# A second form of the pre-layer norm, with prompt and sample columns modulated separately and fewer passes per row block

A Trainium2 kernel in Tile, reviewed for correctness before it was run.

## The reference

~~~python
import jax, jax.numpy as jnp
from jax import lax
import numpy as np
D_MODEL = 1024
BATCH = 1
SEQ = 512
DEPTH = 2
DEC_BATCH = 8
DEC_SEQ = 8
PAST_LEN = 4096
PAGE_SIZE = 128
F32 = jnp.float32
EPS = 1e-6
N_EVEN = (DEPTH + 1) // 2
N_ODD = DEPTH // 2
D_FF = 2816
GLA_H = 4
GLA_DK = D_MODEL // 16
GLA_DV = D_MODEL // 8
GLA_LOWRANK = 16
GLA_TAU = 16.0
GLA_CHUNK = 64
GLA_QK_W = GLA_H * GLA_DK
GLA_V_W = GLA_H * GLA_DV
GMLP_G = 4
GMLP_DG = D_MODEL // 8
GMLP_W = GMLP_G * GMLP_DG
GMLP_CHUNK = 128
AB_SPLITS = (GLA_QK_W, 2 * GLA_QK_W, 2 * GLA_QK_W + GLA_V_W, 2 * GLA_QK_W + 2 * GLA_V_W,
             2 * GLA_QK_W + 2 * GLA_V_W + GLA_LOWRANK, 2 * GLA_QK_W + 2 * GLA_V_W + GLA_LOWRANK + GMLP_W)
AB_IN = 2 * GLA_QK_W + 2 * GLA_V_W + GLA_LOWRANK + 2 * GMLP_W
AB_MIX = GLA_V_W + GMLP_W
ML_INNER = 2 * D_MODEL
ML_H = 4
ML_DH = ML_INNER // ML_H
ML_CONV = 4
ML_BLOCK = 4
ML_NB = ML_INNER // ML_BLOCK
ML_CHUNK = 128
kernel_name = 'hybrid_gla_gmlp_mlstm_macaron_step'
def _rms_norm(x, g):
    xf = x.astype(F32)
    y = xf * lax.rsqrt(jnp.mean(xf * xf, axis=-1, keepdims=True) + EPS)
    return (y * g.astype(F32)).astype(x.dtype)
def _head_layer_norm(x, g):
    xf = x.astype(F32)
    mu = jnp.mean(xf, axis=-1, keepdims=True)
    xc = xf - mu
    var = jnp.mean(xc * xc, axis=-1, keepdims=True)
    return (xc * lax.rsqrt(var + EPS) * g.astype(F32)).astype(x.dtype)
def _modulate(x, shift, scale):
    return x * (1.0 + scale[:, None, :]) + shift[:, None, :]
def _swiglu(x, w_gate, w_up, w_down):
    return (jax.nn.silu(x @ w_gate) * (x @ w_up)) @ w_down
def _to_chunks(a, L):
    B, H, T = a.shape[:3]
    return jnp.moveaxis(a.reshape(B, H, T // L, L, *a.shape[3:]), 2, 0)
def _from_chunks(a):
    a = jnp.moveaxis(a, 0, 2)
    B, H, NC, L = a.shape[:4]
    return a.reshape(B, H, NC * L, *a.shape[4:])
def _gla_chunk(S, inp):
    q, k, v, log_a = inp
    L = q.shape[2]
    causal = jnp.tril(jnp.ones((L, L), dtype=bool))
    b = jnp.cumsum(log_a.astype(F32), axis=2)
    rel = jnp.where(causal[:, :, None], b[:, :, :, None, :] - b[:, :, None, :, :], -jnp.inf)
    scores = jnp.einsum('bhtd,bhsd,bhtsd->bhts', q, k, jnp.exp(rel))
    o = jnp.einsum('bhts,bhsv->bhtv', scores, v) + jnp.einsum('bhtd,bhdv->bhtv', q * jnp.exp(b), S)
    b_last = b[:, :, -1:, :]
    S_new = jnp.exp(b_last)[:, :, 0, :, None] * S + jnp.einsum('bhsd,bhsv->bhdv', k * jnp.exp(b_last - b), v)
    return S_new.astype(S.dtype), o
def _gla_scan(S, q, k, v, log_a):
    T = q.shape[2]
    L = GLA_CHUNK if T % GLA_CHUNK == 0 else T
    S, o = lax.scan(_gla_chunk, S, (_to_chunks(q, L), _to_chunks(k, L), _to_chunks(v, L), _to_chunks(log_a, L)))
    return S, _from_chunks(o)
def _spatial_gate(u, vb, ws, bs):
    B, T = vb.shape[:2]
    L = GMLP_CHUNK if T % GMLP_CHUNK == 0 else T
    w = jnp.tril(ws[:, :L, :L])
    vc = vb.reshape(B, T // L, L, GMLP_G, GMLP_DG)
    z = jnp.einsum('gts,bnsgc->bntgc', w, vc) + bs[:, :L].T[None, None, :, :, None]
    return u * z.reshape(B, T, GMLP_G, GMLP_DG)
def _ab_mixer(h, S, w_in, w_a2, b_a, g_norm, v_norm, ws, bs, w_out):
    B, T, _ = h.shape
    q, k, vg, g, a_lr, u, vb = jnp.split(h @ w_in, AB_SPLITS, axis=-1)
    log_a = jax.nn.log_sigmoid((a_lr @ w_a2 + b_a).astype(F32)) / GLA_TAU
    def heads(a, d):
        return a.reshape(B, T, GLA_H, d).transpose(0, 2, 1, 3)
    S_new, o = _gla_scan(S, heads(q, GLA_DK) * GLA_DK ** -0.5, heads(k, GLA_DK), heads(vg, GLA_DV), heads(log_a, GLA_DK))
    o = _rms_norm(o.transpose(0, 2, 1, 3).astype(h.dtype), g_norm).reshape(B, T, GLA_V_W) * jax.nn.silu(g)
    vb = _rms_norm(vb.reshape(B, T, GMLP_G, GMLP_DG), v_norm)
    yb = _spatial_gate(u.reshape(B, T, GMLP_G, GMLP_DG), vb, ws, bs).reshape(B, T, GMLP_W)
    out = jnp.concatenate([o, yb], axis=-1) @ w_out
    return out, S_new, vb.reshape(B, T, GMLP_W)
def _mlstm_chunk(carry, inp):
    C, n, m = carry
    q, k, v, ig, lf = inp
    L = q.shape[2]
    causal = jnp.tril(jnp.ones((L, L), dtype=bool))
    F = jnp.cumsum(lf.astype(F32), axis=-1)
    igf = ig.astype(F32)
    mf = m.astype(F32)
    log_d = jnp.where(causal, F[..., :, None] - F[..., None, :] + igf[..., None, :], -jnp.inf)
    log_inter = F + mf[..., None]
    m_t = jnp.maximum(log_inter, jnp.max(log_d, axis=-1))
    d = jnp.exp(log_d - m_t[..., None])
    w_inter = jnp.exp(log_inter - m_t)
    s = jnp.einsum('bhtd,bhsd->bhts', q, k) * d
    num = jnp.einsum('bhts,bhsv->bhtv', s, v) + w_inter[..., None] * jnp.einsum('bhvd,bhtd->bhtv', C, q)
    den = jnp.sum(s, axis=-1) + w_inter * jnp.einsum('bhd,bhtd->bht', n, q)
    h = num / jnp.maximum(jnp.abs(den), jnp.exp(-m_t))[..., None]
    m_new = m_t[..., -1]
    w_rows = jnp.exp(F[..., -1:] - F + igf - m_new[..., None])
    decay_prev = jnp.exp(F[..., -1] + mf - m_new)
    C_new = decay_prev[..., None, None] * C + jnp.einsum('bhsv,bhsd->bhvd', v * w_rows[..., None], k)
    n_new = decay_prev[..., None] * n + jnp.einsum('bhs,bhsd->bhd', w_rows, k)
    return (C_new.astype(C.dtype), n_new.astype(n.dtype), m_new.astype(m.dtype)), h
def _mlstm_scan(C, n, m, q, k, v, ig, lf):
    T = q.shape[2]
    L = ML_CHUNK if T % ML_CHUNK == 0 else T
    (C, n, m), h = lax.scan(_mlstm_chunk, (C, n, m),
                            (_to_chunks(q, L), _to_chunks(k, L), _to_chunks(v, L), _to_chunks(ig, L), _to_chunks(lf, L)))
    return C, n, m, _from_chunks(h)
def _blockdiag(x, w):
    B, T, _ = x.shape
    return jnp.einsum('btni,nio->btno', x.reshape(B, T, ML_NB, ML_BLOCK), w).reshape(B, T, ML_INNER)
def _mlstm_mixer(h, C, n, m, conv_buf, w_in, conv_w, conv_b, wq, wk, wv, w_gates, b_gates, g_norm, skip, w_out):
    B, T, _ = h.shape
    xm, z = jnp.split(h @ w_in, 2, axis=-1)
    x_ext = jnp.concatenate([conv_buf.astype(xm.dtype), xm], axis=1)
    new_buf = x_ext[:, T:]
    xc = jax.nn.silu(sum(x_ext[:, j:j + T] * conv_w[j] for j in range(ML_CONV)) + conv_b)
    q = _blockdiag(xc, wq)
    k = _blockdiag(xc, wk)
    v = _blockdiag(xm, wv)
    gates = (jnp.concatenate([q, k, v], axis=-1) @ w_gates + b_gates).astype(F32)
    ig = gates[..., :ML_H].transpose(0, 2, 1)
    lf = jax.nn.log_sigmoid(gates[..., ML_H:]).transpose(0, 2, 1)
    def heads(a):
        return a.reshape(B, T, ML_H, ML_DH).transpose(0, 2, 1, 3)
    C, n, m, hh = _mlstm_scan(C, n, m, heads(q), heads(k) * ML_DH ** -0.5, heads(v), ig, lf)
    hh = hh.transpose(0, 2, 1, 3).astype(h.dtype)
    hn = _head_layer_norm(hh, g_norm.reshape(ML_H, ML_DH)).reshape(B, T, ML_INNER)
    out = (hn + skip * xc) * jax.nn.silu(z)
    return out @ w_out, C, n, m, new_buf
def _trunk(x, c, gla_S, ml_C, ml_n, ml_m, ml_conv, W):
    s_out, v_out, c_out, n_out, m_out, conv_out = [], [], [], [], [], []
    cs = jax.nn.silu(c)
    for l in range(DEPTH):
        mod = cs @ W['ada_w'][l] + W['ada_b'][l]
        sh1, sc1, g1, sh2, sc2, g2, sh3, sc3, g3 = jnp.split(mod, 9, axis=-1)
        h = _modulate(_rms_norm(x, W['ffn_norm'][l, 0]), sh1, sc1)
        x = x + 0.5 * g1[:, None, :] * _swiglu(h, W['ffn_w_gate'][l, 0], W['ffn_w_up'][l, 0], W['ffn_w_down'][l, 0])
        h = _modulate(_rms_norm(x, W['mix_norm'][l]), sh2, sc2)
        if l % 2 == 0:
            e = l // 2
            mix, s_new, v_rows = _ab_mixer(h, gla_S[e], W['ab_w_in'][e], W['gla_w_a2'][e], W['gla_b_a'][e],
                                           W['gla_norm'][e], W['gmlp_norm'][e], W['gmlp_ws'][e], W['gmlp_bs'][e],
                                           W['ab_w_out'][e])
            s_out.append(s_new)
            v_out.append(v_rows)
        else:
            o = l // 2
            mix, C_new, n_new, m_new, buf_new = _mlstm_mixer(
                h, ml_C[o], ml_n[o], ml_m[o], ml_conv[o], W['ml_w_in'][o], W['ml_conv_w'][o], W['ml_conv_b'][o],
                W['ml_wq'][o], W['ml_wk'][o], W['ml_wv'][o], W['ml_w_gates'][o], W['ml_b_gates'][o],
                W['ml_norm'][o], W['ml_skip'][o], W['ml_w_out'][o])
            c_out.append(C_new)
            n_out.append(n_new)
            m_out.append(m_new)
            conv_out.append(buf_new)
        x = x + g2[:, None, :] * mix
        h = _modulate(_rms_norm(x, W['ffn_norm'][l, 1]), sh3, sc3)
        x = x + 0.5 * g3[:, None, :] * _swiglu(h, W['ffn_w_gate'][l, 1], W['ffn_w_up'][l, 1], W['ffn_w_down'][l, 1])
    shf, scf = jnp.split(cs @ W['final_ada_w'] + W['final_ada_b'], 2, axis=-1)
    y = _modulate(_rms_norm(x, W['final_norm']), shf, scf)
    return (y, jnp.stack(s_out), jnp.stack(v_out), jnp.stack(c_out), jnp.stack(n_out), jnp.stack(m_out),
            jnp.stack(conv_out))
def setup_inputs(seed: int = 0) -> dict:
    key = jax.random.key(seed)
    ks = iter(jax.random.split(key, 48))
    D = D_MODEL
    def nrm(shape, scale):
        return jax.random.normal(next(ks), shape, F32) * scale
    def gain(shape):
        return 1.0 + nrm(shape, 0.02)
    inp = {}
    inp['x_prompt'] = nrm((BATCH, SEQ, D), 1.0)
    inp['x_sample'] = nrm((DEC_BATCH, DEC_SEQ, D), 1.0)
    inp['c_prompt'] = nrm((BATCH, D), 1.0)
    inp['c_sample'] = nrm((DEC_BATCH, D), 1.0)
    inp['state_gla_S'] = nrm((N_EVEN, DEC_BATCH, GLA_H, GLA_DK, GLA_DV), GLA_DK ** -0.5)
    inp['state_mlstm_C'] = nrm((N_ODD, DEC_BATCH, ML_H, ML_DH, ML_DH), ML_DH ** -0.5)
    inp['state_mlstm_n'] = nrm((N_ODD, DEC_BATCH, ML_H, ML_DH), ML_DH ** -0.5)
    inp['state_mlstm_m'] = nrm((N_ODD, DEC_BATCH, ML_H), 1.0)
    inp['state_mlstm_conv'] = nrm((N_ODD, DEC_BATCH, ML_CONV - 1, ML_INNER), 1.0)
    inp['ada_w'] = nrm((DEPTH, D, 9 * D), 0.5 * D ** -0.5)
    inp['ada_b'] = nrm((DEPTH, 9 * D), 0.02)
    inp['ffn_norm'] = gain((DEPTH, 2, D))
    inp['ffn_w_gate'] = nrm((DEPTH, 2, D, D_FF), D ** -0.5)
    inp['ffn_w_up'] = nrm((DEPTH, 2, D, D_FF), D ** -0.5)
    inp['ffn_w_down'] = nrm((DEPTH, 2, D_FF, D), D_FF ** -0.5)
    inp['mix_norm'] = gain((DEPTH, D))
    inp['ab_w_in'] = nrm((N_EVEN, D, AB_IN), D ** -0.5)
    inp['gla_w_a2'] = nrm((N_EVEN, GLA_LOWRANK, GLA_QK_W), GLA_LOWRANK ** -0.5)
    inp['gla_b_a'] = nrm((N_EVEN, GLA_QK_W), 0.02)
    inp['gla_norm'] = gain((N_EVEN, GLA_DV))
    inp['gmlp_norm'] = gain((N_EVEN, GMLP_DG))
    inp['gmlp_ws'] = nrm((N_EVEN, GMLP_G, GMLP_CHUNK, GMLP_CHUNK), GMLP_CHUNK ** -0.5)
    inp['gmlp_bs'] = gain((N_EVEN, GMLP_G, GMLP_CHUNK))
    inp['ab_w_out'] = nrm((N_EVEN, AB_MIX, D), AB_MIX ** -0.5)
    inp['ml_w_in'] = nrm((N_ODD, D, 2 * ML_INNER), D ** -0.5)
    inp['ml_conv_w'] = nrm((N_ODD, ML_CONV, ML_INNER), ML_CONV ** -0.5)
    inp['ml_conv_b'] = nrm((N_ODD, ML_INNER), 0.02)
    inp['ml_wq'] = nrm((N_ODD, ML_NB, ML_BLOCK, ML_BLOCK), ML_BLOCK ** -0.5)
    inp['ml_wk'] = nrm((N_ODD, ML_NB, ML_BLOCK, ML_BLOCK), ML_BLOCK ** -0.5)
    inp['ml_wv'] = nrm((N_ODD, ML_NB, ML_BLOCK, ML_BLOCK), ML_BLOCK ** -0.5)
    inp['ml_w_gates'] = nrm((N_ODD, 3 * ML_INNER, 2 * ML_H), (3 * ML_INNER) ** -0.5)
    inp['ml_b_gates'] = jnp.concatenate(
        [nrm((N_ODD, ML_H), 0.1), jnp.linspace(3.0, 6.0, ML_H, dtype=F32)[None, :] + nrm((N_ODD, ML_H), 0.1)], axis=-1)
    inp['ml_norm'] = gain((N_ODD, ML_INNER))
    inp['ml_skip'] = gain((N_ODD, ML_INNER))
    inp['ml_w_out'] = nrm((N_ODD, ML_INNER, D), ML_INNER ** -0.5)
    inp['final_norm'] = gain((D,))
    inp['final_ada_w'] = nrm((D, 2 * D), 0.5 * D ** -0.5)
    inp['final_ada_b'] = nrm((2 * D,), 0.02)
    return inp
def reference(x_prompt, x_sample, c_prompt, c_sample, state_gla_S, state_mlstm_C, state_mlstm_n, state_mlstm_m,
              state_mlstm_conv, ada_w, ada_b, ffn_norm, ffn_w_gate, ffn_w_up, ffn_w_down, mix_norm, ab_w_in,
              gla_w_a2, gla_b_a, gla_norm, gmlp_norm, gmlp_ws, gmlp_bs, ab_w_out, ml_w_in, ml_conv_w, ml_conv_b,
              ml_wq, ml_wk, ml_wv, ml_w_gates, ml_b_gates, ml_norm, ml_skip, ml_w_out, final_norm, final_ada_w,
              final_ada_b):
    W = {'ada_w': ada_w, 'ada_b': ada_b, 'ffn_norm': ffn_norm, 'ffn_w_gate': ffn_w_gate, 'ffn_w_up': ffn_w_up,
         'ffn_w_down': ffn_w_down, 'mix_norm': mix_norm, 'ab_w_in': ab_w_in, 'gla_w_a2': gla_w_a2,
         'gla_b_a': gla_b_a, 'gla_norm': gla_norm, 'gmlp_norm': gmlp_norm, 'gmlp_ws': gmlp_ws,
         'gmlp_bs': gmlp_bs, 'ab_w_out': ab_w_out, 'ml_w_in': ml_w_in, 'ml_conv_w': ml_conv_w,
         'ml_conv_b': ml_conv_b, 'ml_wq': ml_wq, 'ml_wk': ml_wk, 'ml_wv': ml_wv, 'ml_w_gates': ml_w_gates,
         'ml_b_gates': ml_b_gates, 'ml_norm': ml_norm, 'ml_skip': ml_skip, 'ml_w_out': ml_w_out,
         'final_norm': final_norm, 'final_ada_w': final_ada_w, 'final_ada_b': final_ada_b}
    dt = x_prompt.dtype
    B = x_prompt.shape[0]
    z_gla = jnp.zeros((N_EVEN, B, GLA_H, GLA_DK, GLA_DV), dt)
    z_C = jnp.zeros((N_ODD, B, ML_H, ML_DH, ML_DH), dt)
    z_n = jnp.zeros((N_ODD, B, ML_H, ML_DH), dt)
    z_m = jnp.zeros((N_ODD, B, ML_H), dt)
    z_conv = jnp.zeros((N_ODD, B, ML_CONV - 1, ML_INNER), dt)
    y_p, s_p, _, c_p, n_p, m_p, cv_p = _trunk(x_prompt, c_prompt, z_gla, z_C, z_n, z_m, z_conv, W)
    y_s, s_s, v_s, c_s, n_s, m_s, cv_s = _trunk(x_sample, c_sample, state_gla_S, state_mlstm_C, state_mlstm_n,
                                                state_mlstm_m, state_mlstm_conv, W)
    return (y_p, y_s, s_p, s_s, v_s, c_p, c_s, n_p, n_s, m_p, m_s, cv_p, cv_s)
_first_inputs = setup_inputs
def setup_inputs(seed=0):
    import zlib
    import numpy as np
    out = dict(_first_inputs(seed))
    spreads = {}
    factors = {'ffn_norm': 8.0,
     'gla_b_a': 6.041,
     'gla_norm': 194.618,
     'gmlp_norm': 25.557,
     'gmlp_bs': 46.569,
     'ml_norm': 200.0,
     'ml_skip': 200.0,
     'final_norm': 7.46,
     'final_ada_b': 2.811}
    for name, (base, spread) in spreads.items():
        noise = np.random.default_rng([zlib.crc32(name.encode()), seed]).standard_normal(out[name].shape)
        drawn = base * np.exp(spread * noise) if base else spread * noise
        out[name] = __import__('jax').numpy.asarray(drawn.astype(out[name].dtype))
    for name, factor in factors.items():
        out[name] = (out[name] * factor).astype(out[name].dtype)
    return out
_narrow_inputs = setup_inputs
def setup_inputs(seed=0):
    out = dict(_narrow_inputs(seed))
    wider = {'gmlp_norm': 3.34, 'gmlp_bs': 5.16, 'ml_norm': 4.66, 'ml_skip': 7.03}
    for name, times in wider.items():
        mean = out[name].mean()
        out[name] = (mean + times * (out[name] - mean)).astype(out[name].dtype)
    return out
_drawn_inputs = setup_inputs
def setup_inputs(seed=0):
    import zlib
    import numpy as np
    out = dict(_drawn_inputs(seed))
    spreads = {}
    factors = {}
    for name, (base, spread) in spreads.items():
        noise = np.random.default_rng([zlib.crc32(name.encode()), seed]).standard_normal(out[name].shape)
        drawn = base * np.exp(spread * noise) if base else spread * noise
        out[name] = __import__('jax').numpy.asarray(drawn.astype(out[name].dtype))
    for name, factor in factors.items():
        out[name] = (out[name] * factor).astype(out[name].dtype)
    return out
~~~

## The kernel before

This version passed the check below.

Parts that the change does not touch are left out, as marked.

~~~python
from contextlib import ExitStack
import numpy as np
import concourse.bass as bass
import concourse.tile as tile
from concourse import mybir
F32 = mybir.dt.float32
F32R = mybir.dt.float32r
AF = mybir.ActivationFunctionType
ALU = mybir.AluOpType
AX = mybir.AxisListType
PSUM = bass.MemoryType.PSUM
P = 128
D = 1024
KD = 8
TP = 512
NS = 8
LS = 8
TS = NS * LS
T = TP + TS
HT = T // 2
KS = list(range(8))
NC = 1 + NS
FF = 2816
MH = 4
MB = 16
NF = FF // P
FGROUPS = [8, 7, 7]
EPS = 1e-6
# ... lines 29 to 80 left out
ML = {"cw": (16, 4), "cb": (16,), "gbi": (1,), "gbf": (1,), "m0": (8,), "gn": (16,), "skip": (16,), "nT": (4, 4, 8),
      "tri": (128,), "neg": (32,), "sel": (4,), "lok": (1,), "lov": (1,), "one": (1,)}
MW = {"wg": (3, 16, 4, 8), "wb": (3, 16, 4), "hist": (16, 8, 3), "seli": (128,), "self": (128,)}
# ... lines 84 to 94 left out
class Trunk:
    def __init__(self, ctx, tc, ins, outs):
        self.tc, self.nc, self.ins, self.outs = tc, tc.nc, ins, outs
        pool = lambda name, bufs=1, **kw: ctx.enter_context(tc.tile_pool(name=name, bufs=bufs, **kw))
# ... lines 99 to 105 left out
        self.x = c.tile([P, KD, T], F32, name="x")
        self.sh = c.tile([P, 7, KD, NC], F32, name="sh")
        self.am = c.tile([P, 7, KD, NC], F32, name="am")
        self.gm = c.tile([P, 6, KD, NC], F32, name="gm")
        self.adab = c.tile([P, 160], F32, name="adab")
        self.gn = c.tile([P, 7, KD], F32, name="gn")
        self.ones = c.tile([P, P], F32, name="ones")
        self.ident = c.tile([P, P], F32, name="ident")
        self.eps = c.tile([P, 1], F32, name="eps")
        self.cs = c.tile([P, KD, 32], F32, name="cs")
# ... lines 116 to 130 left out
    def w_load(self, upto):
        while self.n_load < min(upto, len(self.units)):
            off, n = self.units[self.n_load]
            t = self.wp.tile([P, 1024], F32, name="wraw", tag="wraw", bufs=3)
# ... lines 135 to 137 left out
    def w_split(self, upto):
        nc = self.nc
        while self.n_split < min(upto, len(self.pieces)):
# ... lines 141 to 143 left out
            hi = self.wp.tile([P, 512], F32R, name="whi", tag="whi", bufs=4)
            lo = self.wp.tile([P, 512], F32R, name="wlo", tag="wlo", bufs=4)
            nc.scalar.copy(hi[:, :n], raw)
            nc.vector.tensor_tensor(out=lo[:, :n], in0=raw, in1=hi[:, :n].bitcast(F32), op=ALU.subtract)
            self.split[self.n_split] = (hi, lo)
            self.n_split += 1
# ... lines 150 to 152 left out
    def piece(self):
# ... lines 154 to 156 left out
        return self.split.pop(i)
    def tile3(self, ps, wh, wl, xh, xl, start, stop):
        mm = self.nc.tensor.matmul
        c = self.cut
        parts = [(slice(512 - c, 512), slice(0, c)), (slice(512, 512 + T - c), slice(c, T))]
        for j, (w, xx) in enumerate(((wh, xh), (wh, xl), (wl, xh))):
            for o, t in parts[::-1] if self.there and j == 1 else parts:
                mm(ps[:w.shape[1], o], w, xx[:, t], start=start and j == 0, stop=stop and j == 2)
    def psum(self):
        return self.psd.tile([P, 1024], F32, name="psd", tag="psd")
    def cols(self, ps):
        return ps[:, 512 - self.cut:512 - self.cut + T]
    def dense_gen(self, xs, order, evac):
        ps = self.psum()
        n = len(order)
        for j in range(n):
            if j % 4 == 0:
                wh, wl = self.piece()
            c = slice(j % 4 * P, j % 4 * P + P)
            k = order[j]
            self.tile3(ps, wh[:, c], wl[:, c], xs[0][k], xs[1][k], j == 0, j == n - 1)
# ... lines 178 to 186 left out
    def pair_gen(self, xs, order):
        ps = [self.psum() for _ in range(2)]
        for j in range(len(order)):
            if j % 4 == 0:
                ws = [self.piece(), self.piece()]
            c = slice(j % 4 * P, j % 4 * P + P)
            for (wh, wl), p in zip(ws, ps):
                self.tile3(p, wh[:, c], wl[:, c], xs[0][order[j]], xs[1][order[j]], j == 0, j == len(order) - 1)
# ... lines 195 to 197 left out
    def ada_dma(self, upto):
        while self.ada_load < min(upto, 80):
            t = self.adap.tile([P, 2048], F32, name="adaw", tag="adaw")
# ... lines 201 to 203 left out
    def ada_gen(self):
        nc = self.nc
        for g in range(10):
            ps = self.psa.tile([P, 512], F32, name="psa", tag="psa")
# ... lines 208 to 215 left out
            sb = self.adas.tile([P, 512], F32, name="adasb", tag="adasb", bufs=1)
            nc.vector.tensor_copy(sb, ps)
            yield
            pt = self.psa.tile([P, 4, 4, 32], F32, name="psa", tag="psa")
# ... lines 220 to 222 left out
            mod = self.adas.tile([P, 16, NC], F32, name="mod", tag="mod", bufs=1)
            mv = mod.rearrange("p (j c) r -> p c j r", c=4)
            bv = self.adab[:, b0:b0 + 16].rearrange("p (j c) -> p c j", c=4)
            for cc in range(4):
                nc.vector.tensor_tensor(out=mv[:, cc], in0=pt[:, cc, :, :NC], in1=bv[:, cc].unsqueeze(2).to_broadcast([P, 4, NC]), op=ALU.add)
            for s in range(2):
                self.mod_post(g * 2 + s, mod[:, s * 8:s * 8 + 8, :])
            self.ada_done = g + 1
            yield
    def mod_post(self, blk, m):
# ... lines 233 to 235 left out
        if w % 3 == 0:
            nc.vector.tensor_copy(self.sh[:, s], m)
        elif w % 3 == 1:
            nc.vector.scalar_tensor_tensor(out=self.am[:, s], in0=m, scalar=1.0,
                                           in1=self.gn[:, s, :].unsqueeze(2).to_broadcast([P, KD, NC]), op0=ALU.add, op1=ALU.mult)
        else:
            nc.vector.tensor_scalar(out=self.gm[:, s], in0=m, scalar1=1.0 if w == 5 else 0.5, scalar2=None, op0=ALU.mult)
    def fill(self, n):
        for _ in range(n):
            if next(self.ada, 0) == 0:
                return
            self.ada_step += 1
    def fill_mm(self, n):
        while n and self.ada_step % 10 < 8:
            self.fill(1)
            n -= 1
    def ada_to(self, g):
        while self.ada_done < g:
            self.fill(1)
    def log_exp(self):
        self.nc.scalar.preload_act_table_set("natural_log_exp_and_others")
    def rsqrt(self, out, in_, scale, tmp):
        self.nc.scalar.activation(tmp, in_, AF.Ln, bias=self.eps[:tmp.shape[0]], scale=scale)
        self.nc.scalar.activation(out, tmp, AF.Exp, scale=-0.5)
    def sumsq(self, k, ss):
        nc = self.nc
        if k == 0:
            self.sqa = self.work.tile([P, T], F32, name="sqa", tag="sqa", bufs=1)
        sq = self.work.tile([P, T], F32, name="sq", tag="sq") if k else self.sqa
        nc.scalar.activation(sq, self.x[:, k, :], AF.Square)
        if 0 < k < KD - 1:
            nc.vector.tensor_tensor(out=self.sqa, in0=self.sqa, in1=sq, op=ALU.add)
        if k >= KD - 2:
            src = self.sqa if k == KD - 2 else sq
            for a in range(2):
                nc.tensor.matmul(ss[a][:, :HT], self.ones, src[:, a * HT:(a + 1) * HT], start=k == KD - 2, stop=k == KD - 1)
    def ps1(self):
        return self.psc.tile([P, 512], F32, name="psc", tag="psc")
    def ss_tiles(self):
        return [self.ps1() for _ in range(2)]
    def norm(self, s, ss, hook=None, mid=None):
        with self.tc.tile_pool(name=f"norm{s}", bufs=1, reuse_waits="tile") as pool:
            self.norm_in(pool, s, ss, hook, mid)
    def norm_in(self, pool, s, ss, hook, mid):
        nc = self.nc
        tt = nc.vector.tensor_tensor
        self.adas = pool
        rstd = self.rstd(pool, ss)
        am, sh = self.am[:, s], self.sh[:, s]
        bc = lambda v, k: v[:, k, 1:].unsqueeze(2).to_broadcast([P, NS, LS])
        def scaled(k):
            y = pool.tile([P, T], F32, name="yn", tag="yn", bufs=4)
            eng = nc.vector if k in (0, 1, 4) else nc.gpsimd
            eng.tensor_tensor(out=y, in0=self.x[:, k, :], in1=rstd, op=ALU.mult)
            return y
        def lo(k, y):
            tt(out=self.xl[:, k, :], in0=y, in1=self.xh[:, k, :].bitcast(F32), op=ALU.subtract)
        ys = [scaled(k) for k in range(3)]
        if mid is not None:
            mid()
        for k in range(KD):
            y = ys[k]
            ysm = y[:, TP:].rearrange("p (b t) -> p b t", b=NS)
            nc.scalar.activation(y[:, :TP], y[:, :TP], AF.Identity, bias=sh[:, k, 0:1], scale=am[:, k, 0:1])
            tt(out=ysm, in0=ysm, in1=bc(am, k), op=ALU.mult)
            tt(out=ysm, in0=ysm, in1=bc(sh, k), op=ALU.add)
            nc.scalar.copy(self.xh[:, k, :], y)
            if k:
                lo(k - 1, ys[k - 1])
            if hook is not None:
                hook(k, y)
            if k + 3 < KD:
                ys.append(scaled(k + 3))
        lo(KD - 1, ys[KD - 1])
    def rstd(self, pool, ss):
        rstd = pool.tile([P, T], F32, name="rstd")
        for a in range(2):
            self.nc.scalar.activation(rstd[:, a * HT:(a + 1) * HT], ss[a][:, :HT], AF.Ln, bias=self.eps, scale=1.0 / D)
        self.nc.scalar.activation(rstd, rstd, AF.Exp, scale=-0.5)
        return rstd
    def final(self, s, ss):
        nc = self.nc
        am, sh = self.am[:, s], self.sh[:, s]
        with self.phase("fin") as pool:
            y = pool.tile([P, KD, TP], F32, name="y")
            ys = pool.tile([P, KD, TS], F32, name="ys")
            rstd = self.rstd(pool, ss)
            sm = ys.rearrange("p k (b t) -> p k b t", b=NS)
            bc = lambda v: v[:, :, 1:].unsqueeze(3).to_broadcast([P, KD, NS, LS])
            gt = nc.gpsimd.tensor_tensor
            gt(out=ys, in0=self.x[:, :, TP:], in1=rstd[:, TP:].unsqueeze(1).to_broadcast([P, KD, TS]), op=ALU.mult)
            gt(out=sm, in0=sm, in1=bc(am), op=ALU.mult)
            gt(out=sm, in0=sm, in1=bc(sh), op=ALU.add)
            for k in range(KD):
                nc.vector.tensor_tensor(out=y[:, k], in0=self.x[:, k, :TP], in1=rstd[:, :TP], op=ALU.mult)
                nc.scalar.activation(y[:, k], y[:, k], AF.Identity, bias=sh[:, k, 0:1], scale=am[:, k, 0:1])
                nc.sync.dma_start(self.outs["yp"][k], y[:, k])
                if k == 4:
                    nc.sync.dma_start(self.outs["ys"], ys)
    def hilo(self, y, hi, lo):
        self.nc.scalar.copy(hi, y)
        self.nc.vector.tensor_tensor(out=lo, in0=y, in1=hi.bitcast(F32), op=ALU.subtract)
    def x_add(self, m, ps, g):
        nc = self.nc
        x = self.x[:, m, :]
        xp = x[:, :TP]
        nc.vector.scalar_tensor_tensor(out=xp, in0=ps[:, :TP], scalar=g[:, m, 0:1], in1=xp, op0=ALU.mult, op1=ALU.add)
        t = self.work.tile([P, TS], F32, name="xs", tag="xs")
        nc.vector.tensor_tensor(out=t.rearrange("p (b t) -> p b t", b=NS), in0=ps[:, TP:].rearrange("p (b t) -> p b t", b=NS),
                                in1=g[:, m, 1:].unsqueeze(2).to_broadcast([P, NS, LS]), op=ALU.mult)
        nc.vector.tensor_tensor(out=x[:, TP:], in0=x[:, TP:], in1=t, op=ALU.add)
    def ada_pool(self, ctx, name, bufs, stop):
        self.adap = ctx.enter_context(self.tc.tile_pool(name=name, bufs=bufs, reuse_waits="tile"))
        self.adas = self.adap
        self.ada_ahead, self.ada_stop = bufs - 1, stop
    def first_norm(self, ss):
        self.norm(0, ss, hook=lambda k, y: self.w_split(4 if k else 0), mid=self.first_rows)
    def first_rows(self):
        self.fill(1)
        self.w_split(2)
# ... lines 356 to 360 left out
    def ffn(self, l, i, ss, fills, gap):
# ... lines 362 to 364 left out
        if s:
            self.norm(s, ss, mid=self.split_next)
        else:
            self.first_norm(ss)
        with ExitStack() as ctx:
# ... lines 370 to 374 left out
            for gi, n in enumerate(FGROUPS):
                hh = [hp.tile([P, T], F32R, name=f"hh{j}", tag=f"hh{j}") for j in range(n)]
                hl = [hp.tile([P, T], F32R, name=f"hl{j}", tag=f"hl{j}") for j in range(n)]
                self.there = gi == 0 or left > 0
                for j in range(n):
                    if gi == 0 and j == 0:
                        pg, pu = self.dense_pair(xs, KS)
                        if self.ada_step % 10 == 8:
# ... lines 383 to 387 left out
                    sg = hp.tile([P, T], F32, name="sg", tag="sg", bufs=2)
# ... lines 389 to 394 left out
                    h = hp.tile([P, T], F32, name="h", tag="h", bufs=2)
                    nc.vector.tensor_tensor(out=h, in0=sg, in1=pu, op=ALU.mult)
                    self.hilo(h, hh[j], hl[j])
                    if gi or j:
                        n_fill = min(left, 1)
                        self.fill(n_fill)
                        left -= n_fill
                self.there = False
                last = gi == len(FGROUPS) - 1
                if last:
                    self.log_exp()
                    ss = self.ss_tiles()
                for m in range(KD):
                    ps = self.dense((hh, hl), range(n))
                    if last and m:
                        self.sumsq(m - 1, ss)
                    self.x_add(m, ps, self.gm[:, s])
                    if last and not fills:
                        self.ada_dma(min(self.ada_load + 1, self.ada_stop))
                f0 += n
# ... lines 415 to 417 left out
    def xk(self):
        return [self.xh[:, k, :] for k in range(KD)], [self.xl[:, k, :] for k in range(KD)]
    def finish(self, ss):
        self.fill_mm(1)
        self.sumsq(KD - 1, ss)
        self.fill_mm(7)
    def pump(self, n):
        while n and self.queue:
            try:
                next(self.queue[0])
# ... lines 428 to 430 left out
    def pump_until(self, ready):
        while not ready():
            self.pump(1)
    def drive(self, gen):
        for n in gen:
            self.pump(n or 0)
    def tokens(self, i):
        return slice(i * P, min((i + 1) * P, T))
    def rows_gen(self, evac):
        mm = self.nc.tensor.matmul
        acc = [self.psd.tile([P, 2, 512], F32, name="psd", tag="psd") for _ in range(2)]
        ps = [acc[i // 2][:, i % 2, :] for i in range(4)] + [self.ps1()[:TS]]
        for k in range(KD):
            wh, wl = self.piece()
            for j, (w, xx) in enumerate(((wh, self.xh), (wh, self.xl), (wl, self.xh))):
                for i in range(5):
                    mm(ps[i], xx[:, k, self.tokens(i)], w, start=k == 0 and j == 0, stop=k == KD - 1 and j == 2)
                if k < KD - 1 or j < 2:
                    yield
# ... lines 450 to 452 left out
    def mixer0(self, ss):
# ... lines 454 to 457 left out
        with ExitStack() as ctx:
            pool = lambda name: self.tc.tile_pool(name=name, bufs=1, reuse_waits="tile")
            c = ctx.enter_context(pool("m0c"))
            z = c.tile([P, 4, T], F32, name="z")
            lh = c.tile([P, 5, 256], F32R, name="lh")
            ll = c.tile([P, 5, 256], F32R, name="ll")
            vr = c.tile([P, 9, P], F32R, name="vr")
            vrs = c.tile([TS, 5, TS], F32R, name="vrs")
            v = c.tile([P, 5, 512], F32, name="v")
            qk = c.tile([P, 2, 2, T], F32, name="qk")
            sg = c.tile([P, 4, T], F32, name="sg")
            def ev_v(i, ps):
                (nc.scalar.copy if i % 2 else nc.vector.tensor_copy)(v[:ps.shape[0], i], ps)
            def ev_q(b, w):
                def evac(ps):
                    act(qk[:, b, w], ps, AF.Copy, scale=1.0 if w else 0.125)
                    done.add((b, w))
                return evac
# ... lines 476 to 483 left out
            o = c.tile([P, 4, T], F32, name="o")
# ... lines 485 to 490 left out
            pair = self.pair_gen(xs, [4, 5, 6, 7, 0, 1, 2, 3])
            def split(src, k0, n):
                for k in range(n):
                    self.hilo(src[:, k], xs[0][k0 + k], xs[1][k0 + k])
                yield
            def proj(n):
# ... lines 497 to 500 left out
            def core(w2):
                qm = w2.tile([P, NS, 2, LS], F32, name="qm")
# ... lines 503 to 510 left out
            with pool("m0g") as w2:
# ... lines 512 to 514 left out
                for _ in self.gla_post(o, sg, gln, (2, 3)):
                    next(rest, None)
                for k in range(2, 4):
                    self.hilo(o[:, k], xs[0][k], xs[1][k])
        with ExitStack() as ctx:
            ctx.enter_context(self.phase("m0s")).tile([P, 6, T], F32, name="spare")
# ... lines 521 to 524 left out
    def gla_gates(self, w2, ss, z, lh, ll, vr, vrs, sg):
# ... lines 526 to 537 left out
        vb = w2.tile([P, 5, 512], F32, name="vb")
        def ev_vb(i, ps):
            (nc.scalar.copy if i % 2 else nc.vector.tensor_copy)(vb[:ps.shape[0], i], ps)
        rows = self.rows_gen(ev_vb)
        def hook(k, y):
            for a in range(2):
                mm(pal[a][32 * (k % 4):32 * (k % 4) + 32, :HT], self.walr[:, k, :], y[:, a * HT:(a + 1) * HT], start=k < 4, stop=k >= 4)
            if k:
                for _ in range(3):
                    next(rows)
        self.norm(1, ss, hook)
        al = w2.tile([P, T], F32, name="al")
        for a in range(2):
            nc.scalar.copy(al[:, a * HT:(a + 1) * HT], pal[a][:, :HT])
        for _ in rows:
            pass
# ... lines 554 to 563 left out
        s4 = w2.tile([P, 5, 4], F32, name="s4")
        r4 = w2.tile([P, 5, 4], F32, name="r4")
# ... lines 566 to 568 left out
        for i in range(5):
# ... lines 570 to 572 left out
            la = w2.tile([P, 256], F32, name="la", tag="la", bufs=2)
            az = w2.tile([P, 256], F32, name="az", tag="az", bufs=2)
            sq = self.work.tile([P, T], F32, name="sq", tag="sq")[:n, :512]
# ... lines 576 to 578 left out
            act(az[:n], la[:n], AF.Abs)
            act(az[:n], az[:n], AF.Exp, scale=-1.0)
            act(az[:n], az[:n], AF.Ln, bias=1.0)
            nc.vector.scalar_tensor_tensor(out=la[:n], in0=la[:n], scalar=0.0, in1=az[:n], op0=ALU.min, op1=ALU.subtract)
            nc.scalar.copy(lh[:n, i], la[:n])
            tt(out=ll[:n, i], in0=la[:n], in1=lh[:n, i].bitcast(F32), op=ALU.subtract)
            yield 4
        self.rsqrt(r4, s4, 1.0 / P, r4)
        yield 4
        def gate(i):
# ... lines 589 to 594 left out
            else:
                for g in range(4):
                    tt(out=z[:, g, TP:].rearrange("p (b t) -> p b t", b=NS), in0=pz[:, g, :TS].rearrange("p (b t) -> p b t", b=NS),
                       in1=bs[:, g, :LS].unsqueeze(1).to_broadcast([P, NS, LS]), op=ALU.add)
        for i in range(5):
            n = rows_n(i)
            vi = g4(vb[:n, i])
            tt(out=vi, in0=vi, in1=r4[:n, i].unsqueeze(2).to_broadcast([n, 4, P]), op=ALU.mult)
            nc.gpsimd.tensor_tensor(out=vi, in0=vi, in1=vn[:n].unsqueeze(1).to_broadcast([n, 4, P]), op=ALU.mult)
            if i == 4:
                nc.scalar.dma_start(self.outs["gv"], vb[:n, i])
# ... lines 606 to 610 left out
    def gla_post(self, o, sg, gln, heads):
        nc = self.nc
        tt, act, mm = nc.vector.tensor_tensor, nc.scalar.activation, nc.tensor.matmul
        sqs = [self.work.tile([P, T], F32, name="sq", tag="sq") for _ in heads]
# ... lines 615 to 617 left out
        for h, sq in zip(heads, sqs):
# ... lines 619 to 621 left out
            for a in range(2):
                act(sq[:, a * HT:(a + 1) * HT], ps[a][:, :HT], AF.Ln, bias=self.eps, scale=1.0 / P)
            act(sq, sq, AF.Exp, scale=-0.5)
            nc.vector.scalar_tensor_tensor(out=o[:, h], in0=o[:, h], scalar=gln, in1=sg[:, h], op0=ALU.mult, op1=ALU.mult)
            tt(out=o[:, h], in0=o[:, h], in1=sq, op=ALU.mult)
# ... lines 627 to 638 left out
    def load(self, pool, name, shape, dtype=F32, eng=None):
        t = pool.tile(shape, dtype, name=name)
        (eng or self.nc.sync).dma_start(t, self.ins[name])
        return t
    def gla(self, c, w2, lh, ll, vr, vrs, masks, bmask, qk, v, o, qm, ready, half):
        nc = self.nc
        tt, act, mm = nc.vector.tensor_tensor, nc.scalar.activation, nc.tensor.matmul
        sts = [c.tile([P, P], F32, name=f"glst{b}") for b in range(2)]
        combos = [(i, b) for b in range(2) for i in (4, 0, 1, 2, 3)]
        def state(b):
            s0 = w2.tile([P, NS, P], F32, name="s0", tag="s0")
            nc.sync.dma_start(s0, self.ins["glaS"][b])
            return s0
        def expo(i, b):
            n, nl = (P, 9) if i < 4 else (TS, 5)
            vv = (vr if i < 4 else vrs).rearrange("s l t -> s (l t)")
            e = w2.tile([P, 9, P], F32, name="e", tag="e")
            e = e if i < 4 else e.rearrange("p l t -> p (l t)")[:, :nl * n].rearrange("p (l t) -> p l t", l=nl)
            ef = e.rearrange("p l t -> p (l t)")
            for j in range(0, n * nl, 384):
                m = min(384, n * nl - j)
                ps = self.ps1()
                mm(ps[:, :m], lh[:n, i, b * P:(b + 1) * P], vv[:, j:j + m], start=True, stop=False)
                mm(ps[:, :m], ll[:n, i, b * P:(b + 1) * P], vv[:, j:j + m], start=False, stop=True)
                act(ef[:, j:j + m], ps[:, :m], AF.Exp)
            tok = self.tokens(i)
            ke = w2.tile([P, 8, P], F32, name="ke", tag="ke", bufs=2)
            qe = w2.tile([P, 8, P], F32, name="qe", tag="qe", bufs=2)
            tt(out=ke[:, :nl - 1, :n], in0=e[:, 1:nl], in1=qk[:, b, 1, tok].unsqueeze(1).to_broadcast([P, nl - 1, n]), op=ALU.mult)
            nc.gpsimd.tensor_tensor(out=qe[:, :nl - 1, :n], in0=e[:, :nl - 1], in1=qk[:, b, 0, tok].unsqueeze(1).to_broadcast([P, nl - 1, n]), op=ALU.mult)
            d = w2.tile([P, NS], F32, name="dec", tag="dec", bufs=3)
            if i < 4:
# ... lines 671 to 674 left out
        def scores(i, b, hh, ke, qe):
            n, lv = (P, range(7)) if i < 4 else (TS, range(4, 7))
            rows = slice(64 * hh, 64 * hh + 64)
            ps = [self.ps1().rearrange("p (l t) -> p l t", l=4) for _ in range((len(lv) + 4) // 4)]
            at = lambda j: ps[j // 4][:n, j % 4, :n]
# ... lines 680 to 683 left out
            s = w2.tile([P, P], F32, name="sc", tag="sc", bufs=4)
# ... lines 685 to 690 left out
        def out(i, b, s0, sc, ke, qe, dec):
            st = sts[b]
            n, nl = (P, 7) if i < 4 else (TS, 3)
            rows = [slice(64 * hh, 64 * hh + 64) for hh in range(2)]
            if i == 4:
                for hh in range(2):
                    nc.gpsimd.tensor_copy(qm[rows[hh], :, hh], qe[rows[hh], 0, :TS].rearrange("p (b t) -> p b t", b=NS))
                po = self.ps1()[:, :P].rearrange("p (b h t) -> p b h t", b=NS, h=2)
                for hh in range(2):
                    h = 2 * b + hh
                    mm(po[:, :, hh], v[:, i, h * P:(h + 1) * P], sc[hh][:, :n], start=hh == 0, stop=False)
                for s in range(NS):
                    mm(po[:, s], s0[:, s], qm[:, s].rearrange("p h t -> p (h t)"), start=False, stop=s == NS - 1)
                for hh in range(2):
                    nc.scalar.copy(o[:, 2 * b + hh, TP:].rearrange("p (b t) -> p b t", b=NS), po[:, :, hh])
                yield 1
            else:
                for hh in range(2):
# ... lines 709 to 711 left out
                    if i:
                        mm(po[:, :n], st[rows[hh]], qe[rows[hh], 0, :n], start=False, stop=True)
                    nc.scalar.copy(o[:, h, self.tokens(i)], po[:, :n])
            pk = self.ps1()
            nc.tensor.transpose(pk[:n, :P], ke[:, nl, :n], self.ident)
            kt = w2.tile([P, P], F32, name="kt", tag="kt", bufs=2)
            nc.scalar.copy(kt[:n], pk[:n, :P])
            yield 1
            if i < 4:
# ... lines 721 to 730 left out
                return
            tt(out=s0, in0=s0, in1=dec.unsqueeze(2).to_broadcast([P, NS, P]), op=ALU.mult)
            pd = self.ss_tiles()
            for hh in range(2):
                h = 2 * b + hh
                for x in range(2):
                    vm = w2.tile([TS, 512], F32, name="vm", tag="vm", bufs=2)
                    nc.gpsimd.tensor_tensor(out=vm.rearrange("p (b v) -> p b v", b=4), in0=v[:TS, i, h * P:(h + 1) * P].unsqueeze(1).to_broadcast([TS, 4, P]),
                                            in1=bmask[:, 4 * x:4 * x + 4].unsqueeze(2).to_broadcast([TS, 4, P]), op=ALU.mult)
                    yield 1
                    mm(pd[x][64 * hh:64 * hh + 64, :], kt[:TS, 64 * hh:64 * hh + 64], vm, start=True, stop=True)
# ... lines 742 to 765 left out
    def start(self):
        nc = self.nc
        ins = self.ins
        ct = self.work.tile([P, T], F32, name="sq", tag="sq")[:, :KD * NC].rearrange("p (k r) -> p k r", k=KD)
# ... lines 770 to 775 left out
        with ExitStack() as ctx:
            ctx.enter_context(self.phase("spare0")).tile([P, 6, T], F32, name="spare")
# ... lines 778 to 790 left out
    def phase(self, name):
        return self.tc.tile_pool(name=name, bufs=1, reuse_waits="tile")
    def operands(self, ctx, name):
        pool = ctx.enter_context(self.phase(name))
        self.xh = pool.tile([P, KD, T], F32R, name="xh")
        self.xl = pool.tile([P, KD, T], F32R, name="xl")
        return pool
    def mixer1(self, ss):
        nc = self.nc
        with ExitStack() as ctx:
# ... lines 801 to 803 left out
            self.rq = r.tile([P, TP], F32, name="rq")
            self.qm = r.tile([P, 200], F32, name="qm")
            self.ca = r.tile([P, 6, 4], F32, name="ca")
            self.em = r.tile([P, 6, 4], F32, name="em")
            self.wc = r.tile([P, 4, 4], F32, name="wc")
            self.wr = r.tile([P, 4, 64], F32, name="wr")
            self.ds = r.tile([P, 4, 2, 32], F32, name="ds")
            self.wd = r.tile([P, 4, 72], F32, name="wd")
            self.np_ = r.tile([P, MH, 4], F32, name="np")
            self.ns = r.tile([P, MH, 4, NS], F32, name="ns")
# ... lines 814 to 819 left out
            with ExitStack() as c1:
                pool = self.operands(c1, "xb")
                self.mlw = cut(self.load(pool, "mlw", [P, size(MW)], eng=nc.gpsimd), MW)
                self.norm(4, ss, mid=self.split_next)
                self.ml_in(c1.enter_context(self.phase("m1a")))
            with self.phase("m1x") as xp:
                hz = xp.tile([P, 4, 2, T], F32R, name="hz")
# ... lines 827 to 830 left out
                with ExitStack() as c2:
                    c2.enter_context(self.phase("spare1")).tile([P, 3, T], F32, name="spare")
# ... lines 833 to 845 left out
    def ml_in(self, w1):
        nc, ml = self.nc, self.ml
        tt, act, mm = nc.vector.tensor_tensor, nc.scalar.activation, nc.tensor.matmul
        stt = nc.vector.scalar_tensor_tensor
        gp = nc.gpsimd
        sm = lambda t: t.rearrange("p (b t) -> p b t", b=NS)
        mw = self.mlw
        wg = w1.tile([P, 2, MB, 32], F32, name="wg")
        wt = w1.tile([P, MB, 8], F32, name="wt")
        gp.memset(wg, 0.0)
        def gate_weights(dst, mat):
            for o in range(4):
                d = wg[:, dst, :, :8]
                first = o == 0 and mat != 1
                t = d if first else wt
                gp.tensor_tensor(out=t, in0=mw["wg"][:, mat, :, o, :], in1=mw["wb"][:, mat, :, o].unsqueeze(2).to_broadcast([P, MB, 8]), op=ALU.mult)
                if not first:
                    gp.tensor_tensor(out=d, in0=d, in1=t, op=ALU.add)
        for dst, mat in ((0, 0), (0, 1), (1, 2)):
            gate_weights(dst, mat)
        self.adas = w1
        xck = w1.tile([P, MB, T], F32, name="xck")
        xms_ = w1.tile([P, MB, TS], F32, name="xms")
        cvo = w1.tile([P, MB, 27], F32, name="cvo")
# ... lines 870 to 872 left out
        def xm_block(f, ps):
            xm = w1.tile([P, T], F32, name="xm", tag="xm", bufs=4)
# ... lines 875 to 879 left out
            y = w1.tile([P, T], F32, name="cy", tag="cy", bufs=2)
            cw = ml["cw"][:, f]
            nc.vector.tensor_scalar(out=y[:, :TP], in0=xm[:, :TP], scalar1=cw[:, 3:4], scalar2=None, op0=ALU.mult)
            for j in range(1, 4):
                stt(out=y[:, j:TP], in0=xm[:, :TP - j], scalar=cw[:, 3 - j:4 - j], in1=y[:, j:TP], op0=ALU.mult, op1=ALU.add)
            ext = w1.tile([P, NS, 11], F32, name="ext", tag="ext", bufs=2)
            gp.tensor_copy(ext[:, :, :3], mw["hist"][:, f])
            gp.tensor_copy(ext[:, :, 3:], sm(xm[:, TP:]))
            ys = sm(y[:, TP:])
            gp.tensor_scalar(out=ys, in0=ext[:, :, 3:], scalar1=cw[:, 3:4], scalar2=None, op0=ALU.mult)
            for j in range(1, 4):
                stt(out=ys, in0=ext[:, :, 3 - j:11 - j], scalar=cw[:, 3 - j:4 - j], in1=ys, op0=ALU.mult, op1=ALU.add)
            conv.append((f, y))
            gp.tensor_copy(cvo[:, f, :3], xm[:, TP - 3:TP])
            gp.tensor_copy(cvo[:, f, 3:].rearrange("p (b t) -> p b t", b=NS), ext[:, :, 8:])
            gp.tensor_copy(xms_[:, f], xm[:, TP:])
        def silu():
            f, y = conv.pop()
            act(xck[:, f], y, AF.Silu, bias=ml["cb"][:, f:f + 1])
            nc.scalar.dma_start(self.sx[f, :, 1], xck[:, f, :TP])
        def gates(f):
# ... lines 901 to 905 left out
        for f in range(MB):
# ... lines 907 to 911 left out
            ps = pair[f] if f < 2 else self.dense(xs, KS)
            if f >= 3 and f % 2:
                gates(f - 3)
            xm_block(f, ps)
# ... lines 916 to 919 left out
        for f in range(MB):
# ... lines 921 to 923 left out
            zs = w1.tile([P, T], F32, name="zs", tag="cy", bufs=2)
            act(zs, ps, AF.Silu)
            zp = w1.tile([P, 2, T], F32, name="zp", tag="zp", bufs=2)
            nc.vector.tensor_scalar(out=zp[:, 0], in0=zs, scalar1=ml["gn"][:, f:f + 1], scalar2=None, op0=ALU.mult)
            stt(out=zp[:, 1], in0=xck[:, f], scalar=ml["skip"][:, f:f + 1], in1=zs, op0=ALU.mult, op1=ALU.mult)
            h, k = divmod(f, 4)
            for a in range(2):
# ... lines 931 to 938 left out
    def ml_rows(self, w, pg):
# ... lines 940 to 943 left out
        row = lambda name: w.tile([P, T], F32, name=name, tag="xm", bufs=4)
# ... lines 945 to 947 left out
        ones, brk = [self.work.tile([P, T], F32, name="sq", tag="sq") for _ in range(2)]
# ... lines 949 to 953 left out
        ig, f, lf = row("ig"), row("fg"), row("lf")
        for dst, sel, bias in ((f, "self", "gbf"), (ig, "seli", "gbi")):
            ps = self.ss_tiles()
            for a in range(2):
                mm(ps[a][:, :HT], self.mlw[sel], gs[:, a * HT:(a + 1) * HT], start=True, stop=True)
                ts(out=dst[:, a * HT:(a + 1) * HT], in0=ps[a][:, :HT], scalar1=ml[bias], scalar2=None, op0=ALU.add)
            yield
        act(lf, f, AF.Abs)
        self.log_exp()
        act(lf, lf, AF.Exp, scale=-1.0)
        act(lf, lf, AF.Ln, bias=1.0)
        yield
        nc.vector.scalar_tensor_tensor(out=lf, in0=f, scalar=0.0, in1=lf, op0=ALU.min, op1=ALU.subtract)
        F, a, M = f, ig, gs
        nc.vector.tensor_tensor_scan(F, ones, lf, 0.0, ALU.mult, ALU.add)
        tt(out=a, in0=ig, in1=F, op=ALU.subtract)
        yield
        nc.vector.tensor_tensor_scan(M, brk, a, 0.0, ALU.add, ALU.max)
        tt(out=sm(M[:, TP:]), in0=sm(M[:, TP:]), in1=ml["m0"].unsqueeze(2).to_broadcast([P, NS, LS]), op=ALU.max)
        m = lf
        tt(out=m, in0=F, in1=M, op=ALU.add)
        yield
        mo = w.tile([P, 9], F32, name="mo")
        cp(mo[:, :1], m[:, TP - 1:TP])
        cp(mo[:, 1:], m[:, TP + LS - 1::LS])
        nc.sync.dma_start(self.outs["m"], mo[:4])
        q = lambda g: slice(32 * g, 32 * g + 32)
        rq = self.rq
        cp(rq[q(0)], a[q(0), :TP])
        ts(out=rq[q(1)], in0=M[q(1), :TP], scalar1=-1.0, scalar2=None, op0=ALU.mult)
        ts(out=rq[q(2)], in0=m[q(2), :TP], scalar1=-1.0, scalar2=None, op0=ALU.mult)
        ts(out=rq[q(3)], in0=a[q(3), :TP], scalar1=M[q(3), TP - 1:TP], scalar2=None, op0=ALU.subtract)
        yield
        qm = self.qm
        tt(out=sm(qm[:, :64]), in0=ml["m0"].unsqueeze(2).to_broadcast([P, NS, LS]), in1=sm(M[:, TP:]), op=ALU.subtract)
        cp(qm[:, 64:72], qm[:, LS - 1:64:LS])
        ts(out=qm[:, 72:136], in0=M[:, TP:], scalar1=-1.0, scalar2=None, op0=ALU.mult)
        tt(out=sm(qm[:, 136:]), in0=sm(a[:, TP:]), in1=M[:, TP + LS - 1::LS].unsqueeze(2).to_broadcast([P, NS, LS]), op=ALU.subtract)
        rs = w.tile([P, NS, 4, LS], F32, name="rs")
# ... lines 993 to 1026 left out
    def sample_load(self, h):
        self.bd = self.bp.tile([P, 4, 3, P], F32, name="bd", tag="bd")
        self.sxt = self.bp.tile([P, 4, 2, TS], F32, name="sxt", tag="sxt")
        self.nc.sync.dma_start(self.sxt, self.sxs[:, 4 * h:4 * h + 4])
        self.nc.sync.dma_start(self.bd, self.ins["bd"][h])
    def block_load(self, upto):
        while self.n_bx < min(upto, MB):
            bx = self.bp.tile([P, 2, TP], F32, name="bx", tag="bx", bufs=2)
# ... lines 1035 to 1037 left out
    def c_load(self, upto):
        while self.n_cu < min(upto, 32):
            t = self.pp.tile([P, 4, 512], F32, name="cu", tag="cu", bufs=4)
# ... lines 1041 to 1043 left out
    def ml_heads(self, p, hz):
# ... lines 1045 to 1049 left out
        t = lambda name, shape, dt=F32: p.tile(shape, dt, name=name)
# ... lines 1051 to 1090 left out
    def t512(self):
        return self.pp.tile([P, 512], F32, name="t512", tag="t512", bufs=2)
    def ml_sample(self, h):
# ... lines 1094 to 1100 left out
        pk, pv = [self.psd.tile([P, 2, 512], F32, name="psd", tag="psd") for _ in range(2)]
# ... lines 1102 to 1138 left out
        w = self.work.tile([P, T], F32, name="sqa", tag="sqa", bufs=1)[:, :2 * TS].rearrange("p (a n) -> p a n", a=2)
# ... lines 1140 to 1158 left out
    def ml_den(self, pd, em):
        n = pd.shape[1]
        den = self.pp.tile([P, 8], F32, name="den", tag="den", bufs=3)
# ... lines 1162 to 1165 left out
    def ml_head(self, h):
# ... lines 1167 to 1178 left out
        for j in range(4):
            f = 4 * h + j
            bx, bd = self.bx.pop(f), self.bd
            pq = self.psd.tile([P, 2, 512], F32, name="psd", tag="psd")
# ... lines 1183 to 1245 left out
    def ml_norm(self, pn, d2):
        nc = self.nc
        col = self.pp.tile([P, 16], F32, name="col", tag="col", bufs=4)
# ... lines 1249 to 1255 left out
        hn = self.work.tile([P, T], F32, name="sq", tag="sq")[:, :512]
        nc.scalar.activation(hn, pn, AF.Identity, bias=col[:, 11:12], scale=col[:, 9:10])
        return hn
    def z_load(self, h, t):
        z = self.pp.tile([P, 4, 2, P], F32, name="zt", tag="zt", bufs=2)
# ... lines 1261 to 1280 left out
    def ml_units(self, h, den):
# ... lines 1282 to 1284 left out
        for x in range(2):
            pa = self.psa.tile([P, 512], F32, name="psa", tag="psa")
            mm(pa, flat(self.pst[:, x]), self.vc[:, x], start=True, stop=False)
            for dt in range(4):
# ... lines 1289 to 1294 left out
                for g2 in range(2):
                    pu = self.psd.tile([P, 2, 512], F32, name="psd", tag="psd")
# ... lines 1297 to 1309 left out
    def ml_state(self, h):
# ... lines 1311 to 1315 left out
        for g in range(4):
# ... lines 1317 to 1329 left out
            cs = self.t512() if g < 3 else self.work.tile([P, T], F32, name="sqa", tag="sqa", bufs=1)[:, :512]
# ... lines 1331 to 1347 left out
_OUTS = {"yp": (KD, P, TP), "ys": (P, KD, TS), "gv": (TS, 512), "Sp": (2, P, P), "Ss": (2, P, NS, P), "Cp": (MH, 4, P, 512), "Cs": (32, P, 4, 512),
# ... lines 1349 to 1452 left out
def kernel(**inputs):
# ... lines 1454 to 1457 left out
    ins = {n: nc.dram_tensor(n, v.shape, mybir.dt.from_np(v.dtype), kind="ExternalInput").ap() for n, v in arrays.items()}
    outs = {n: nc.dram_tensor(n, s, F32, kind="ExternalOutput").ap() for n, s in _OUTS.items()}
# ... lines 1460 to 1464 left out
~~~

## The change

Every pre-layer norm except the one before the first mixer now goes through `norm_split`. For the 512 prompt columns, the scale `am` is folded into the multiply by `rstd`. ScalarE then adds the shift while writing the high part `xh`, and one VectorE instruction forms the low part `xl`, which saves a full pass per block. The 64 sample columns of several blocks are handled together in one small tile. A separate ordering (`late`) serves the first norm, whose modulation rows are only finished in the `mid` callback.

~~~diff
--- before.py
+++ after.py
@@ -281,8 +281,10 @@
         tt = nc.vector.tensor_tensor
         self.adas = pool
         rstd = self.rstd(pool, ss)
         am, sh = self.am[:, s], self.sh[:, s]
+        if s != 1:
+            return self.norm_split(pool, rstd, am, sh, hook, mid)
         bc = lambda v, k: v[:, k, 1:].unsqueeze(2).to_broadcast([P, NS, LS])
         def scaled(k):
             y = pool.tile([P, T], F32, name="yn", tag="yn", bufs=4)
             eng = nc.vector if k in (0, 1, 4) else nc.gpsimd
@@ -306,8 +308,59 @@
                 hook(k, y)
             if k + 3 < KD:
                 ys.append(scaled(k + 3))
         lo(KD - 1, ys[KD - 1])
+    def norm_split(self, pool, rstd, am, sh, hook, mid):
+        nc = self.nc
+        tt, stt = nc.vector.tensor_tensor, nc.vector.scalar_tensor_tensor
+        ys = {}
+        small = pool.tile([P, KD, TS], F32, name="ysm")
+        late = mid is self.first_rows if mid is not None else False
+        def scaled(k):
+            y = ys[k] = pool.tile([P, T], F32, name="yn", tag="yn", bufs=4)[:, :TP]
+            if late:
+                tt(out=y, in0=self.x[:, k, :TP], in1=rstd[:, :TP], op=ALU.mult)
+            else:
+                stt(out=y, in0=self.x[:, k, :TP], scalar=am[:, k, 0:1], in1=rstd[:, :TP], op0=ALU.mult, op1=ALU.mult)
+        def sample(k0, k1):
+            k = slice(k0, k1)
+            n = k1 - k0
+            y = small[:, k]
+            yb = y.rearrange("p k (b t) -> p k b t", b=NS)
+            bc = lambda v: v[:, k, 1:].unsqueeze(3).to_broadcast([P, n, NS, LS])
+            tt(out=y, in0=self.x[:, k, TP:], in1=rstd[:, TP:].unsqueeze(1).to_broadcast([P, n, TS]), op=ALU.mult)
+            tt(out=yb, in0=yb, in1=bc(am), op=ALU.mult)
+            tt(out=yb, in0=yb, in1=bc(sh), op=ALU.add)
+            nc.scalar.copy(self.xh[:, k, TP:], y)
+            tt(out=self.xl[:, k, TP:], in0=y, in1=self.xh[:, k, TP:].bitcast(F32), op=ALU.subtract)
+        def high(k):
+            nc.scalar.activation(self.xh[:, k, :TP], ys[k], AF.Identity, bias=sh[:, k, 0:1], scale=am[:, k, 0:1] if late else 1.0)
+        def low(k):
+            if late:
+                stt(out=ys[k], in0=ys[k], scalar=am[:, k, 0:1], in1=sh[:, k, 0:1].to_broadcast([P, TP]), op0=ALU.mult, op1=ALU.add)
+                tt(out=self.xl[:, k, :TP], in0=ys[k], in1=self.xh[:, k, :TP].bitcast(F32), op=ALU.subtract)
+            else:
+                stt(out=self.xl[:, k, :TP], in0=ys[k], scalar=sh[:, k, 0:1], in1=self.xh[:, k, :TP].bitcast(F32), op0=ALU.add, op1=ALU.subtract)
+        if late:
+            for k in range(3):
+                scaled(k)
+            mid()
+            sample(0, 2)
+        else:
+            scaled(0)
+            sample(0, 2)
+            scaled(1)
+        for k in range(KD):
+            high(k)
+            if not late and k == 0:
+                mid()
+            if k + 2 < KD and k + 2 not in ys:
+                scaled(k + 2)
+            low(k)
+            if k == 0:
+                sample(2, KD)
+            if hook is not None:
+                hook(k, None)
     def rstd(self, pool, ss):
         rstd = pool.tile([P, T], F32, name="rstd")
         for a in range(2):
             self.nc.scalar.activation(rstd[:, a * HT:(a + 1) * HT], ss[a][:, :HT], AF.Ln, bias=self.eps, scale=1.0 / D)
~~~

## The check

The check is the build for the chip, then a run in the instruction-level simulator with its race detector on. The run must end, and the outputs must be finite and agree with the reference within bounds. The ways it can end:

A. it passes
B. a data race: two accesses to the same memory (SBUF, PSUM or DRAM) that nothing orders, a PSUM bank conflict among them
C. a semaphore race: a wait that different increments can meet, or an increment or clear that is not ordered with a wait and can change what the wait sees
D. deadlock or hang: instructions wait on each other for ever, whether the build finds the cycle, the simulator stops, or the run times out
E. NaN or inf turns up in an output or on the way
F. wrong values: finite, but they differ from the reference by more than the check allows
G. a read of memory that was never written or still holds another tile's data, or an access out of bounds
H. the build refuses the kernel: no space, an operand or instruction that the hardware rules do not allow, or a check of the builder such as low-precision accumulation
I. the chip stops the program with an error

## The review, before the run

**Which branch runs (least trusted).** Two orderings hang on `late = mid is self.first_rows if mid is not None else False`.

`first_rows` is a plain method, and `first_norm` passes `mid=self.first_rows`. Each attribute access through an instance builds a new bound-method object. `mid` holds one such object and the expression on the right makes another, so `is` gives False. An `==` would give True. `late` is therefore False for every norm, s = 0 included, and the late ordering is dead code.

**What this does to s = 0.** `am[:, 0]` and `sh[:, 0]` are written only by `mod_post` for blocks 0 and 1. That is the last of the ten steps of group 0 in `ada_gen`: eight matmul steps, the copy to `adasb`, then transposes and `mod_post`.

- The old code emitted only `x * rstd` before `mid()`, and read `am` and `sh` after it.
- `first_rows` opens with `self.fill(1)`. `norm_in` sets `self.adas = pool`, so steps 8 and 9 can take `adasb` and `mod` from the norm pool.
- `finish` stops its fills at step 8 of ten.

The end of `first_rows` and the body of `start` are left out, but all this fits group 0 being completed inside `mid`. The new late branch says the same: it keeps `am` and `sh` out of everything before `mid()`.

With `late` False, the order emitted at s = 0 is:

1. `scaled(0)` reads `am[:, 0, 0, 0:1]` as the scalar of `stt`.
2. `sample(0, 2)` reads `am` and `sh` for the eight sample rows.
3. `scaled(1)` reads `am`.
4. `high(0)` reads `sh`.
5. `mid()` writes `am[:, 0]` and `sh[:, 0]`.

Tile takes dependencies from program order. The later writes are ordered after these reads, and nothing makes the reads wait for the values. No earlier write to either tile is visible, since group 0 is the first `mod_post`. The first touch of `am` is thus a read of bytes never written. If the tools let it through, the scalar is NaN and goes straight into `xh[:, 0]`, `xh[:, 1]` and the first FFN matmuls.

**The other norms (s = 2, 3, 4, 5).** `late` False is the intended path. Their groups should have been emitted earlier, because the old `norm_in` also needed them right after `mid`. All pass `mid=self.split_next`, so the unconditional `mid()` at k = 0 never calls None. s = 1 keeps the old path, whose hook needs `y`; the s = 0 hook ignores its second argument.

**Checked and found safe**
- Slots of `yn`: four slots, first written in order 0 to 7. `scaled(4)` is emitted at k = 2, after `low(0)`, so slot reuse cannot form a cycle.
- Space: `small` adds 8·64·4 = 2048 bytes per partition. With four `yn` slots (9216), `rstd` (2304), `adasb` (2048) and `mod` (576), the pool is about 16 KB. It closes before the larger FFN tiles (about 46 KB) or `m1a` open.
- Coverage: prompt columns get all k from `high` and `low`; sample columns get 0–1 and 2–7 from the two `sample` calls.
- Shapes: `bc` gives [P, n, 8, 8] against `yb` of the same shape, the form `final` already uses.
- Operands: `am` and `sh` scalars are fp32 [P, 1]. The Trainium skill (VectorE: DVE Perf Modes) allows a per-partition [P, 1] scalar operand. All inputs start at partition 0.
- PSUM: `norm_split` opens no bank; only `rstd` reads `ss`, as before.
- Semaphores: all come from Tile; none are hand-written.
- Numerics: `xl = (y + sh) - xh` uses the value `high` rounds. Only the multiplication order changes, which is fp32 rounding.

**Which symptom comes first.** It should be reported as a read of unwritten memory, at build or in the simulator. NaN is the close alternative. It passes only if `start` already finishes group 0.

Chances: A 7, B 1, C 1, D 5, E 28, F 2, G 50, H 5, I 1.

Forecast: G.

## The result

The version read memory that it had not written, or went out of bounds.

~~~text
RuntimeError: Attempt to read data for sbuf tensor am_75 (id: 8) accessed memory that's uninitialized
~~~

## The repair

A later version passed the same check. Against the failing version:

~~~diff
--- before.py
+++ after.py
@@ -308,19 +308,19 @@
                 hook(k, y)
             if k + 3 < KD:
                 ys.append(scaled(k + 3))
         lo(KD - 1, ys[KD - 1])
     def norm_split(self, pool, rstd, am, sh, hook, mid):
         nc = self.nc
         tt, stt = nc.vector.tensor_tensor, nc.vector.scalar_tensor_tensor
         ys = {}
         small = pool.tile([P, KD, TS], F32, name="ysm")
-        late = mid is self.first_rows if mid is not None else False
+        late = mid == self.first_rows
         def scaled(k):
             y = ys[k] = pool.tile([P, T], F32, name="yn", tag="yn", bufs=4)[:, :TP]
             if late:
                 tt(out=y, in0=self.x[:, k, :TP], in1=rstd[:, :TP], op=ALU.mult)
             else:
                 stt(out=y, in0=self.x[:, k, :TP], scalar=am[:, k, 0:1], in1=rstd[:, :TP], op0=ALU.mult, op1=ALU.mult)
         def sample(k0, k1):
             k = slice(k0, k1)
             n = k1 - k0
~~~

## Why

The cause is one line of Python: `late = mid is self.first_rows if mid is not None else False`. `first_rows` is a method. `first_norm` reads it once, in `mid=self.first_rows`, which creates a bound-method object. The test in `norm_split` reads it again and creates a second one while the first is still alive. `is` compares the objects themselves, so the result is False for every norm, the first included.

With `late` False, the norm with s = 0 takes the ordering meant for norms whose modulation is already complete. Its program order is:

1. `scaled(0)` issues the `stt` with `scalar=am[:, k, 0:1]`.
2. `sample(0, 2)` multiplies by `bc(am)` and adds `bc(sh)`.
3. `scaled(1)` reads `am` again.
4. `high(0)` reads `sh`.
5. Only then does `if not late and k == 0:` call `mid()`.

`am` is written by `mod_post`, which `ada_gen` calls at the end of each group. The values for s = 0 belong to the first group. `first_rows` begins with `self.fill(1)`, and the code before the change read `am` and `sh` only after `mid()`. That version passed, so the values exist by the end of `mid()`.

In the new order the reads stand ahead of the writes in program order. Tile takes its dependencies from that order. It makes the later write wait for the earlier reads, and gives the reads no write of `am` or `sh` to wait for. The simulator then finds the bytes never written: `Attempt to read data for sbuf tensor am_75 (id: 8) accessed memory that's uninitialized`.

The repair replaces the test with `late = mid == self.first_rows`. Bound methods compare equal when they have the same instance and the same function, so the first norm now gets True. Three plain `x * rstd` products come first, then `mid()`, then everything that reads `am` and `sh`. This cures the order; it adds no memset and hides no read.

Dropping `if mid is not None else False` changes nothing, because None compared with a method is False. No other line of the code differs, so the rest of `norm_split`, including the folded scale, the batched sample columns and the `late` branch, stands as first written. The repaired version passed the same check.

The message names the tensor, not the instruction. Whether `scaled(0)`, a multiply in `sample(0, 2)` or `scaled(1)` raised it is not shown; `scaled(0)` is the first in program order. The end of `first_rows` and the lines of `mod_post` that map a block to its slot are left out, so the exact step that writes `am[:, 0]` is inferred from the order in the old version and in the `late` branch.

## On a chip

Yes, by the code: nothing orders those reads after the writes, so row blocks 0 and 1 of the first norm would be scaled by whatever bytes the tile's SBUF held, and, unless those happened to be the right values, wrong operands would go on to the first FFN. What SBUF holds there at that moment is not shown, and no chip run is shown.

## The review in hindsight

The review was right in cause and in letter. The deciding step was to evaluate the flag that selects the branch before tracing either branch: "`mid` holds one such object and the expression on the right makes another, so `is` gives False."

From there it listed the emitted order for s = 0 and put `mid()` after four consumers of `am` or `sh`. It also used the dead `late` branch as evidence: that branch keeps both tiles out of everything before `mid()`, which shows when the values become available.

It kept a fair reserve where lines were missing, since `start` could have finished the group earlier and the end of `first_rows` could not be read. The failing run closes that reserve: `am` had bytes unwritten when they were read. Its second choice, NaN, would have had the same cause; the simulator refused the read before a NaN could show in an output.

## What to carry to other kernels

When a change selects between two instruction orders by a Python flag, evaluate the flag for each caller before reading the branches; a bound method compared with `is` against a fresh attribute access gives False even for the same method, where `==` gives True. When a pass is moved or folded so that it uses an operand earlier, find the operand's writer and check that it comes first in program order. Tile orders conflicting accesses as the code emits them, so a read emitted before its writer is not made to wait for it.
